# A change to a kernel

A Trainium2 kernel in raw Bass. Each change is traced through the code before it is run; then its result is given, and at the end why.

## The inputs

From the reference program:

~~~python
D_MODEL = 1024
BATCH = 1
SEQ = 256
DEPTH = 4
DEC_BATCH = 8
DEC_SEQ = 1
PAST_LEN = 2048
PAGE_SIZE = 128
N_MIXERS = 3
D_FF = 4 * D_MODEL
RMS_EPS = 1e-6
NEG_BIG = -1e30
GDN_HEADS = 8
GDN_DK = D_MODEL // GDN_HEADS
GDN_DV = D_MODEL // GDN_HEADS
GDN_KEY = GDN_HEADS * GDN_DK
GDN_VAL = GDN_HEADS * GDN_DV
GDN_CONV_CH = 2 * GDN_KEY + GDN_VAL
GDN_IN = GDN_CONV_CH + GDN_VAL + 2 * GDN_HEADS
CONV_W = 4
GDN_CHUNK = 64
ML_HEADS = 4
ML_DV = D_MODEL // ML_HEADS
ML_DK = ML_DV // 2
ML_IN = ML_HEADS * (2 * ML_DK + ML_DV) + D_MODEL + 2 * ML_HEADS
ML_CHUNK = 64
GATE_CAP = 15.0
RW_HEAD = 64
RW_HEADS = D_MODEL // RW_HEAD
RW_DECAY_LORA = 64
RW_A_LORA = 64
RW_GATE_LORA = 160
RW_GN_EPS = 64e-5
N_GDN_LAYERS = (DEPTH + 2) // 3
N_MLSTM_LAYERS = (DEPTH + 1) // 3
N_RWKV_LAYERS = DEPTH // 3
kernel_name = "hybrid_gdn_mlstm_rwkv7_decode_step"
~~~

The reference program's inputs, by name, type and shape:

~~~text
x_prompt: float32 [1, 256, 1024]
x_sample: float32 [8, 1, 1024]
state_gdn_conv: float32 [2, 8, 3, 3072]
state_gdn_S: float32 [2, 8, 8, 128, 128]
state_mlstm_C: float32 [1, 8, 4, 128, 256]
state_mlstm_n: float32 [1, 8, 4, 128]
state_mlstm_m: float32 [1, 8, 4]
state_rwkv_shift: float32 [1, 8, 1024]
state_rwkv_S: float32 [1, 8, 16, 64, 64]
norm_mix: float32 [4, 1024]
norm_ffn: float32 [4, 1024]
norm_final: float32 [1024]
gdn_w_in: float32 [2, 1024, 4112]
gdn_conv_w: float32 [2, 3072, 4]
gdn_a_log: float32 [2, 8]
gdn_dt_bias: float32 [2, 8]
gdn_norm_w: float32 [2, 128]
gdn_w_out: float32 [2, 1024, 1024]
ml_w_in: float32 [1, 1024, 3080]
ml_b_if: float32 [1, 8]
ml_norm_w: float32 [1, 1024]
ml_w_out: float32 [1, 1024, 1024]
rw_mu: float32 [1, 6, 1024]
rw_w_rkv: float32 [1, 3, 1024, 1024]
rw_w_o: float32 [1, 1024, 1024]
rw_w0: float32 [1, 1024]
rw_w1: float32 [1, 1024, 64]
rw_w2: float32 [1, 64, 1024]
rw_a0: float32 [1, 1024]
rw_a1: float32 [1, 1024, 64]
rw_a2: float32 [1, 64, 1024]
rw_g1: float32 [1, 1024, 160]
rw_g2: float32 [1, 160, 1024]
rw_k_k: float32 [1, 1024]
rw_k_a: float32 [1, 1024]
rw_r_k: float32 [1, 16, 64]
rw_lnx_w: float32 [1, 1024]
rw_lnx_b: float32 [1, 1024]
ffn_w1: float32 [4, 1024, 4096]
ffn_w2: float32 [4, 4096, 1024]
~~~

## The kernel

This version passes the check below. Parts that the changes do not touch are left out, as marked.

~~~python
import concourse.bass as bass
from concourse import mybir
from contextlib import ExitStack
import math
F32 = mybir.dt.float32
F32R = mybir.dt.float32r
ALU = mybir.AluOpType
ACT = mybir.ActivationFunctionType
AX = mybir.AxisListType
P = 128
D = 1024
KT = D // P
SEQ = 256
NS = 8
T = SEQ + NS
C = 128
FF = 4 * D
DEPTH = 4
GH = 8
MH = 4
RH = 16
UNIT = 256
UT = UNIT // P
# ... lines 24 to 26 left out
GATE_CAP = 15.0
HD = 64
# ... lines 29 to 33 left out
RW_LN_SHIFT = 10.0 * math.log(2.0)
# ... lines 35 to 40 stand in the diff
class Counts:
    def __init__(self):
        self.waited, self.given, self.handed = {}, {}, {}
        self.tiles = self.units = self.parts = 0
    def seen(self, sem, n=1):
        self.waited[sem] = self.waited.get(sem, 0) + n
        return self.waited[sem]
    def up(self, sem, n=1):
        self.given[sem] = self.given.get(sem, 0) + n
        return n
    def own(self, sem):
        return self.given.get(sem, 0)
    def expect(self, sem, n=1):
        self.handed[sem] = self.handed.get(sem, 0) + n
        return self.handed[sem]
def flat(ap, n):
    names = "abcd"[:len(ap.shape)]
    v = ap.rearrange(" ".join(names) + " -> (" + " ".join(names) + ")")
    return v.rearrange("(r n) -> r n", n=n)
def hybrid_trunk(nc, a, o):
    ctx = ExitStack()
    with ctx:
        place = {}
        def sb(name, shape):
            place[name] = nc.sbuf_base
            return ctx.enter_context(nc.sbuf_tensor(name, shape, F32))
        x = sb("x", [P, KT, T])
        hn = sb("hn", [P, KT, T])
        acts = sb("acts", [P, 8 * KT, T])
# ... lines 70 to 75 stand in the diff
        vec1 = sb("vec1", [P, P])
# ... lines 77 to 85 stand in the diff
        rows = sb("rows", [P, 5, T + NS])
        cols = sb("cols", [P, 4, 16])
        rstd = sb("rstd", [P, 2, T])
# ... lines 89 to 100 left out
        lnc = sb("lnc", [P, 2])
        glm = sb("glm", [P, 4 * GH])
# ... lines 103 to 108 stand in the diff
        X6, Z6, M6, PX6 = (tri[:, i].rearrange("p a (b c) -> p (a b) c", b=2) for i in range(4))
# ... lines 110 to 121 left out
        RG = rows[:, 2]
# ... lines 123 to 128 left out
        def semaphore(name):
            return ctx.enter_context(nc.semaphore(name))
# ... lines 131 to 138 left out
        ms_ev = semaphore("ms_ev")
# ... lines 140 to 159 left out
        gexp_ok = semaphore("gexp_ok")
        gln_ok = semaphore("gln_ok")
# ... lines 162 to 164 left out
        rstd_ok = semaphore("rstd_ok")
# ... lines 166 to 168 left out
        mln_ok = gexp_ok
# ... lines 170 to 173 left out
        mgate_ev = semaphore("mgate_ev")
        rk_ev = semaphore("rk_ev")
# ... lines 176 to 178 left out
        gabs_ok = semaphore("gabs_ok")
        os_ok = semaphore("os_ok")
# ... lines 181 to 184 left out
        mabs_ok = gabs_ok
        mbias_ok = os_ok
# ... lines 187 to 193 left out
        ar_ok = semaphore("ar_ok")
# ... lines 195 to 197 left out
        cum_ev = semaphore("cum_ev")
        dot_ev = semaphore("dot_ev")
# ... lines 200 to 204 left out
        hn_ok = semaphore("hn_ok")
# ... lines 206 to 210 left out
        shT_ev = semaphore("shT_ev")
# ... lines 212 to 214 left out
        conv_ev = cum_ev
        g_ok = ar_ok
        gate_ev = dot_ev
# ... lines 218 to 229 left out
        nT_ev = shT_ev
# ... lines 231 to 237 left out
        lin_rdy = semaphore("lin_rdy")
        whi_ok = semaphore("whi_ok")
        wlo_ok = semaphore("wlo_ok")
        hnh_ok = semaphore("hnh_ok")
        hnl_ok = semaphore("hnl_ok")
# ... lines 243 to 245 left out
        gn2_mm = semaphore("gn2_mm")
# ... lines 247 to 257 left out
        mgate_mm = gn2_mm
# ... lines 259 to 262 left out
        gate_mm = semaphore("gate_mm")
# ... lines 264 to 267 left out
        cum_mm = semaphore("cum_mm")
# ... lines 269 to 275 left out
        rg_mm = semaphore("rg_mm")
        shT_mm = semaphore("shT_mm")
        sw_mm = semaphore("sw_mm")
        vec_T = semaphore("vec_T")
        x_T = semaphore("x_T")
        conv_T = cum_mm
# ... lines 282 to 292 left out
        nT_mm = rg_mm
# ... lines 294 to 303 left out
        gp_in = semaphore("gp_in")
        consts = semaphore("consts")
        crow_in = semaphore("crow_in")
        lm_ok = semaphore("lm_ok")
        nrow_in = semaphore("nrow_in")
# ... lines 309 to 311 left out
        vec_in = semaphore("vec_in")
        wba_in = semaphore("wba_in")
# ... lines 314 to 360 left out
        ac_step = semaphore("ac_step")
        dv_step = semaphore("dv_step")
        po_step = semaphore("po_step")
        w_in = [semaphore(f"w_in{n}") for n in range(RING)]
        def A(i, n=1):
            return acts[:, 8 * i:8 * (i + n), :]
# ... lines 367 to 381 left out
        def rowbuf(i, nrow, ncol):
            return acts[0:nrow, 8 * i:, :].rearrange("p a b -> p (a b)")[:, 0:ncol]
        swin = rowbuf(7, P, 24 * NS * 4).rearrange("p (n s j) -> p n s j", n=24, s=NS)
        trif = tri[:].rearrange("p a m c -> p (a m c)")
        ml_read = trif[:, 4 * D:4 * D + MH * (2 * P + 1)].rearrange("p (h v) -> p h v", h=MH)
        nrow = trif[0:MH * NS, 4 * D + 1100:4 * D + 1100 + P]
        msm = trif[:, 4 * D + 1300:4 * D + 1940].rearrange("p (i n) -> p i n", n=MH * NS)
# ... lines 389 to 410 left out
        early = A(2).rearrange("p a b -> p (a b)")[:, 4 * T:8 * T]
# ... lines 412 to 459 left out
        def on(name, shape, base, tiles=0):
# ... lines 461 to 464 left out
        gdn_hi = on("gdn_hi", [P, KT, T], "acts", 4 * KT)
        mlstm_hi = on("mlstm_hi", [P, KT, T], "acts", 3 * KT)
        mixer_lo = on("mixer_lo", [P, KT, T], "hn")
        MVM, krow_m, vrow_m = (nc.alloc_sbuf_tensor_at(n, [P, w], F32R, offset=place["tri"] + 4 * at)
                               for n, w, at in (("mvm", NS * 2 * P, 0), ("krow_m", P, 3520), ("vrow_m", 2 * P, 3648)))
# ... lines 470 to 478 stand in the diff
        units, made = [], {lin_rdy: 0, w_part: 0, lo_mm: 0, wlo_ok: 0}
# ... lines 480 to 528 left out
        for n, (copies, _) in enumerate(units):
# ... lines 530 to 544 left out
        def _(sp):
# ... lines 546 to 568 left out
        def _(pe):
            count = Counts()
            last_read = {}
            def mm(out, lhsT, rhs, start=True, stop=True):
                return nc.tensor.matmul(out, lhsT, rhs, start=start, stop=stop)
# ... lines 574 to 581 stand in the diff
                    last = mm(ps[b][:, 0:T], ones[:], sq[:, 0, :], True, summed == KT)
                    count.seen(sq_ok, summed)
                for k in range(summed, KT):
                    pe.wait_ge(sq_ok, count.seen(sq_ok))
                    last = mm(ps[b][:, 0:T], ones[:], sq[:, k, :], k == 0, k == KT - 1)
                last.then_inc(ms_mm, count.up(ms_mm))
                last_read[b] = ms_ev, count.expect(ms_ev)
# ... lines 589 to 605 left out
            def split_linear(hi, lo, n_cols, evac, ready, kch=1, hooks=(), banks=8):
                for u in range(n_cols // UNIT):
                    for kc in range(kch):
                        for t in range(UT):
# ... lines 610 to 623 left out
                            else:
                                last.then_inc(lin_rdy, count.up(lin_rdy))
                                done = evac(UT * u + t) if banks < 8 else evac
# ... lines 627 to 633 left out
                    if kch > 1:
# ... lines 635 to 640 stand in the diff
                        pe.wait_ge(lm_ok, count.seen(lm_ok))
# ... lines 642 to 654 left out
                    for h in range(2):
# ... lines 656 to 660 left out
                        for m in range(8 * h, 8 * h + 8):
                            at = slice((m % 8) * HD, (m % 8 + 1) * HD)
# ... lines 663 to 671 left out
                        if (l, 2 + h) in fill:
# ... lines 673 to 695 stand in the diff
                    pe.wait_ge(*last_read[b])
# ... lines 697 to 700 left out
                def cumulate_decays():
# ... lines 702 to 712 left out
                def sum_squares():
                    pe.wait_ge(l2sq_ok, count.seen(l2sq_ok))
                    b = 6
                    pe.wait_ge(*last_read[b])
                    for h in range(GH):
                        hot = ehot[:, 31 - h:63 - h]
                        mm(ps[b][64:96, 0:T], hot, A(5, 2)[:, GH + h, :], h == 0, h == GH - 1)
                        mm(ps[b][96:128, 0:T], hot, A(5, 2)[:, h, :], h == 0, h == GH - 1)
                    pe.wait_ge(kqs_ok, count.seen(kqs_ok))
                    mm(ps[b][:, T:T + GH * NS], ones[:], qk_s).then_inc(sums_mm, count.up(sums_mm))
                    last_read[b] = smp_ok, count.expect(smp_ok)
# ... lines 724 to 744 left out
                def decay_exponents():
# ... lines 746 to 766 left out
                def grams():
# ... lines 768 to 774 stand in the diff
                    pe.wait_ge(st_in, count.seen(st_in, 16))
                    b = 6
                    pe.wait_ge(*last_read[b])
                    for g in range(2):
                        cut = slice(g * P, (g + 1) * P)
# ... lines 780 to 951 left out
# ... lines 952 to 973 stand in the diff
# ... lines 974 to 979 left out
                def cumulate_forget():
# ... lines 981 to 994 left out
                def sample_gates():
# ... lines 996 to 1006 left out
                def sample_rows():
# ... lines 1008 to 1039 left out
                def outer_pair(h, q):
# ... lines 1041 to 1047 stand in the diff
                osq0, mo0 = count.waited.get(osq_ok, 0), count.waited.get(mo_ok, 0)
                def sample_norm():
# ... lines 1050 to 1052 left out
                    sq = msm[:, 14:16].rearrange("p a (b s) -> p (a b) s", s=NS).rearrange("p (h r) s -> p h r s", r=2)
# ... lines 1054 to 1419 left out
            for k in range(KT):
# ... lines 1421 to 1423 left out
                tp(ps[b][:, SEQ:T], rowbuf(3, NS, D)[:, k * P:(k + 1) * P]).then_inc(x_T, count.up(x_T))
                last_read[b] = x_upd, count.expect(x_upd)
            pe.wait_ge(vec_in, count.seen(vec_in, 16 * VEC_LOADS))
# ... lines 1427 to 1440 stand in the diff
                for h in range(2):
# ... lines 1442 to 1448 left out
        def _(ac):
            count = Counts()
            def act(out, in_, f, bias=0.0, scale=1.0):
                return nc.scalar.activation(out, in_, f, bias=bias, scale=scale)
            def exp_ln_table():
                nc.scalar.preload_act_table_set("natural_log_exp_and_others")
            def c(i, n=P):
                return cst[0:n, i:i + 1]
            def rsqrt(out, tmp, in_, eps, scale, evac, done, exp_bias=None, power=-0.5):
                act(tmp, in_, ACT.Ln, bias=eps, scale=scale).then_inc(evac, count.up(evac))
# ... lines 1459 to 1471 stand in the diff
                if count.parts >= SPLITS:
                    used, value = parts[count.parts - SPLITS][2]
                    ac.wait_ge(used, value)
# ... lines 1475 to 1480 stand in the diff
                    act(hi[:, k, :], hn[:, k, :], ACT.Copy).then_inc(hnh_ok, count.up(hnh_ok))
            def out_projection(i):
                ac.wait_ge(lin_rdy, count.tiles + 1)
# ... lines 1484 to 1497 left out
            def mlp(i):
# ... lines 1499 to 1513 left out
                for n in range(FF // P - LEAD):
# ... lines 1515 to 1538 stand in the diff
                    if n < 16:
                        ac.wait_ge(ac_step, count.own(ac_step))
                        act(A(5, 2)[:, n, 0:SEQ], acts[:, n, 0:SEQ], ACT.Square)
                ac.wait_ge(cw_in, 16 * (j + 1))
                for n in range(32):
# ... lines 1544 to 1546 left out
                    if n < 24:
                        act(tail[:, n, :], src[:, SEQ - 3:T], ACT.Copy)
                        act(acts[:, n, 0:SEQ], src[:, 0:SEQ], ACT.Copy, scale=cw[:, n, 3:4]).then_inc(pre_ok, count.up(pre_ok))
                    else:
# ... lines 1551 to 1556 stand in the diff
                        ac.wait_ge(sconv_ok, count.seen(sconv_ok))
# ... lines 1558 to 1639 left out
                for n in range(6):
                    ac.wait_ge(tl_mm, count.seen(tl_mm))
                    act(rowbuf(5, 3 + NS, 3 * D)[:, n * 512:(n + 1) * 512], ps[TL_BANKS[n]][0:3 + NS, :], ACT.Copy).then_inc(
# ... lines 1643 to 1664 stand in the diff
                        ac.wait_ge(mkv_mm, count.seen(mkv_mm))
                        act(ml_srow, ps[6][:, 0:2 * P], ACT.Copy).then_inc(mkv_ev, count.up(mkv_ev))
                    ac.wait_ge(lin_rdy, count.tiles)
                    if n == 14:
                        ac.wait_ge(mrow_ok, count.seen(mrow_ok))
                        act(rows[0:MH, 3, SEQ:], rows[0:MH, 3, SEQ:], ACT.Exp)
                        act(rows[0:MH, 4, 0:T], rows[0:MH, 4, 0:T], ACT.Exp).then_inc(mrow_exp, count.up(mrow_exp))
                    act(acts[:, n, :], ps[(count.tiles - 1) % 4][:, 0:T], ACT.Copy if n < 16 else ACT.Sigmoid).then_inc(
# ... lines 1673 to 1678 stand in the diff
                    e = ml_e[:, h]
                    act(e[:, 1, :], ps[0][:, C:SEQ], ACT.Exp, bias=cols[:, 1, h:h + 1], scale=-1.0)
                    act(e[:, 0::2, :], e[:, 0::2, :], ACT.Exp, scale=-1.0).then_inc(mE_exp, count.up(mE_exp))
                    act(cols[:, 3, 2 * h:2 * h + 2], cols[:, 2, 2 * h:2 * h + 2], ACT.Exp).then_inc(
# ... lines 1683 to 1873 left out
            at = 0
            for w, n in ((a["norm_mix"], 32), (a["norm_ffn"], 32), (a["norm_final"], 8), (a["ml_norm_w"], 8), (a["rw_mu"], 48)):
                ac.dma_start(rowbuf(0, P, P)[at:at + n, :], flat(w, P)).then_inc(vec_in, 16)
                at += n
# ... lines 1878 to 1892 stand in the diff
                    ac.wait_ge(y_mm, count.seen(y_mm))
                    last = act(rowbuf(1 + t, n, D)[:, h * 512:(h + 1) * 512], ps[2 * t + h][0:n, :], ACT.Copy)
                    last.then_inc(y_ev, count.up(y_ev))
        @block.vector
        def _(dv):
            count = Counts()
            def tt(out, in0, in1, op):
                return nc.vector.tensor_tensor(out, in0, in1, op)
            def ts(out, in0, s0, op0, s1=None, op1=None):
                if op1 is None:
                    return nc.vector.tensor_scalar(out, in0, s0, None, op0)
                return nc.vector.tensor_scalar(out, in0, s0, s1, op0, op1)
            def stt(out, in0, s, op0, in1, op1):
# ... lines 1906 to 1917 stand in the diff
                tt(h1[:, n % 2, :], ps[(count.tiles - 1) % 8][:, 0:T], rstd[:, 1, :], ALU.mult).then_inc(dv_step, count.up(dv_step))
                dv.wait_ge(dv_step, count.own(dv_step))
                tt(x[:, n, :], x[:, n, :], h1[:, n % 2, :], ALU.add).then_inc(x_upd, count.up(x_upd))
# ... lines 1921 to 1924 left out
            def weight_lo():
                n, t, _, space = parts[count.parts]
                count.parts += 1
                dv.wait_ge(whi_ok, count.parts)
# ... lines 1929 to 1938 stand in the diff
                        dv.wait_ge(ml_out, prompt_stores(i))
                dv.wait_ge(hnh_ok, count.seen(hnh_ok))
                stt(hn_split[:, 1, k, :], x[:, k, :], vec1[:, V_FFN + KT * i + k:V_FFN + KT * i + k + 1], ALU.mult,
                    hn_split[:, 0, k, :], ALU.subtract).then_inc(hnl_ok, count.up(hnl_ok))
# ... lines 1943 to 1995 left out
            def gdn(j):
                def conv_states():
                    for h in range(2):
                        dv.wait_ge(conv_T, count.seen(conv_T))
# ... lines 2000 to 2031 stand in the diff
                    tt(swin[:, a0:a1], swin[:, a0:a1], bc(cw[:, a0:a1], NS, 2), ALU.mult).then_inc(dv_step, count.up(dv_step))
                    dv.wait_ge(dv_step, count.own(dv_step))
                    nc.vector.tensor_reduce(acts[:, a0:a1, SEQ:T], swin[:, a0:a1], AX.X, ALU.add).then_inc(
                        sconv_ok, count.up(sconv_ok))
                dv.wait_ge(cw_in, count.seen(cw_in, 16))
                for n in range(24):
                    dv.wait_ge(pre_ok, count.seen(pre_ok))
                    src = ps[n % 4]
                    for tap in range(3):
# ... lines 2041 to 2043 left out
                        if tap < 2:
                            last.then_inc(dv_step, count.up(dv_step))
# ... lines 2046 to 2051 stand in the diff
                    if n == 11:
                        dv.wait_ge(gc_mm, count.seen(gc_mm))
                        copy(RG[0:2 * GH, 0:SEQ], ps[5][0:2 * GH, 0:SEQ]).then_inc(dv_step, count.up(dv_step))
# ... lines 2055 to 2131 left out
                def sample_gates():
# ... lines 2133 to 2184 left out
                gate_columns(3)
# ... lines 2186 to 2198 stand in the diff
                ts(r[1][:, 0:T], r[1][:, 0:T], GATE_CAP, ALU.mult).then_inc(dv_step, count.up(dv_step))
# ... lines 2200 to 2205 stand in the diff
                dv.wait_ge(mg_ok, count.own(mg_ok))
                s = slice(SEQ, T)
# ... lines 2208 to 2210 left out
                tt(r[2][:, s], r[3][:, s], r[0][:, s], ALU.max).then_inc(dv_step, count.up(dv_step))
                dv.wait_ge(dv_step, count.own(dv_step))
                tt(r[3][:, s], r[3][:, s], r[2][:, s], ALU.subtract).then_inc(dv_step, count.up(dv_step))
# ... lines 2214 to 2220 stand in the diff
                for _ in range(5):
                    weight_lo()
# ... lines 2223 to 2574 left out
            dv.wait_ge(vec_T, count.seen(vec_T))
            copy(vec1[:], ps[0][:, 0:P])
# ... lines 2577 to 2583 stand in the diff
        @block.gpsimd
        def _(po):
            count = Counts()
            gp_ = nc.gpsimd
            def load(dst, src, done):
                po.dma_start(dst, src).then_inc(done, count.up(done, 16))
# ... lines 2590 to 2601 left out
            def masks():
# ... lines 2603 to 2624 left out
                def done(ins):
                    ins.then_inc(po_step, count.up(po_step))
                    po.wait_ge(po_step, count.own(po_step))
                for g, r in enumerate(halves):
                    at = slice(g * HD, (g + 1) * HD)
# ... lines 2630 to 2707 left out
            def sum_squares(sq, n):
                po.wait_ge(sq_ok, count.seen(sq_ok))
                for k in range(1, n):
                    po.wait_ge(sq_ok, count.seen(sq_ok))
                    if k > 1:
                        po.wait_ge(po_step, count.own(po_step))
                    last = gp_.tensor_tensor(sq[:, 0, :], sq[:, 0, :], sq[:, k, :], ALU.add)
                    if k < n - 1:
                        last.then_inc(po_step, count.up(po_step))
                last.then_inc(ssq_ok, count.up(ssq_ok))
                count.seen(sq_ok, KT - n)
            def load_gdn(i):
# ... lines 2720 to 2734 stand in the diff
                po.wait_ge(mrow_ok, count.seen(mrow_ok))
                load(o["m_p"][0, 0].rearrange("(h a) -> h a", a=1), rows[0:MH, 2, 0:1], ml_out)
# ... lines 2737 to 2742 left out
                for h in range(MH):
                    load(o["n_s"][0, :, h, :], nout[h * NS:(h + 1) * NS, :], ml_out)
                load(o["n_p"][0, 0], nout[32:36, :], ml_out)
# ... lines 2746 to 2757 stand in the diff
                po.wait_ge(ss_out, state_stores(0))
                load(st[:].rearrange("p (n r) v -> p n (r v)", r=2), a["state_mlstm_C"][0].rearrange("s h k v -> k (s h) v"), st_in)
            def rwkv(j):
# ... lines 2761 to 2793 left out
                for n in range(2):
# ... lines 2795 to 2801 stand in the diff
                for s in range(NS):
                    load(rS[:, :, s, :], a["state_rwkv_S"][0, s].rearrange("(q h) v k -> (h v) q k", h=2), rS_in)
            count.seen(sq_ok, KT)
            for i in range(DEPTH):
                (load_gdn, load_mlstm, load_rwkv)[i % 3](i)
                if i == 0:
# ... lines 2808 to 2814 stand in the diff
                dst = o["y_p"][0, t * P:(t + 1) * P, :] if t < 2 else o["y_s"][:, 0, :]
                load(dst, rowbuf(1 + t, n, D), y_out)
# ... lines 2817 to 2850 left out
~~~

## The check

Each version is built for the chip and then run in the instruction-level simulator with its race detector on. The run must end, and the outputs must be finite and agree with the reference within bounds. A version can fail by a data race, a semaphore race, a deadlock, NaN or inf, wrong values, a read of memory that it has not written, or a refusal by the build. The simulator fills memory that was never written with NaN and refuses most reads of bytes that still belong to an earlier tile. The race detector takes semaphore waits and drains, with what follows from them, as order. Queue order serves between TensorE's matmuls and transposes, except in the row-tile case below; on another engine it does not order a compute instruction's write after an earlier compute instruction's read, whatever the distance. It also counts as data races, when nothing orders them, two engines on one PSUM bank and 32-partition quadrant, reads included; two matmuls from different row tiles of one tiling mode into one bank and quadrant; and two Pool instructions in which different Q7 cores both read or both write the same 16 partitions, the cores being counted from each operand's start partition. A wait on an engine's compute instruction covers its earlier compute instructions. Most reads of SBUF or PSUM bytes last written under another tensor's name are refused, padding included.

## Change 1, to the kernel above

~~~diff
--- before.py
+++ after.py
@@ -35,6 +35,7 @@
 VEC_LOADS = 13
 SPLITS = 4
 LEAD = 3
+EARLY = 2
 V_MIX, V_FFN, V_FINAL, V_ML, V_MU = 0, 32, 64, 72, 80
 V_W0, V_A0, V_KK, V_KA, V_RK, V_LNW, V_LNB, V_GN = 0, 8, 16, 24, 32, 40, 48, 56
 ONE, EPS, QSCALE, RW_SHIFT, RW_EPS, ZERO = range(6)
@@ -70,6 +71,8 @@
         ring = sb("ring", [P, RING, KT, UNIT])
         st = sb("st", [P, 64, P])
         ident = sb("ident", [P, P])
+        wba = sb("wba", [P, KT, 2 * GH])
+        wb_hi = ctx.enter_context(nc.sbuf_tensor("wb_hi", [P, P], F32R))
         ones = sb("ones", [P, P])
         upper = sb("upper", [P, P])
         negm = sb("negm", [P, P])
@@ -77,9 +80,8 @@
         vec2 = sb("vec2", [P, 58])
         pair = sb("pair", [P, P])
         cst = sb("cst", [P, 6])
-        wba = sb("wba", [P, KT, 2 * GH])
         cw = sb("cw", [P, 24, 4])
-        gp = sb("gp", [GH, 4])
+        gates_p = sb("gp", [40, 4])
         tail = sb("tail", [P, 24, 3 + NS])
         tri = sb("tri", [P, 6, 8, P])
         vk = sb("vk", [P, 2, 8, P])
@@ -103,6 +105,7 @@
         gl = sb("gl", [P, 4 * GH])
         rep = sb("rep", [P, GH + 2])
         sel4 = sb("sel4", [P, P])
+        gp = gates_p[0:GH]
         ps = [ctx.enter_context(nc.psum_tensor(f"ps{i}", [P, 512], F32)) for i in range(8)]
         AT, X, Z, QK, M, PX = (tri[:, i] for i in range(6))
         halves = (slice(0, HD), slice(HD, P))
@@ -470,9 +473,13 @@
         MVS = nc.alloc_sbuf_tensor_at("mvs", [P, 2, D], F32R, offset=place["hn"])
         krow_r, vrow_r = (nc.alloc_sbuf_tensor_at(n, [P, 2 * P], F32R, offset=place["rows"] + 4 * (T + NS) * i)
                           for i, n in enumerate(("krow_r", "vrow_r")))
+        wb_lo = nc.alloc_sbuf_tensor_at("wb_lo", [P, P], F32R, offset=place["wba"])
+        wb_raw = wba[:].rearrange("p k n -> p (k n)")
+        def wb_cut(ap, n):
+            return ap.rearrange("p (a h) -> p a h", h=GH)[:, :, 0:n]
+        wb_at = wb_raw.rearrange("p (a q k h) -> p a q k h", a=2, q=2, k=4)
         hn_split = nc.alloc_sbuf_tensor_at("hn_split", [P, 2, KT, T], F32R, offset=place["tri"])
         h1_split = nc.alloc_sbuf_tensor_at("h1_split", [P, 2, FF // P, T], F32R, offset=place["acts"])
-        squares = trif[:, 0:KT * T].rearrange("p (k t) -> p k t", k=KT)
         relu = trif[:, 2 * KT * T:(2 * KT + 4) * T].rearrange("p (n t) -> p n t", n=4)
         h1 = trif[:, (2 * KT + 4) * T:(2 * KT + 6) * T].rearrange("p (n t) -> p n t", n=2)
         gdn_out = []
@@ -574,8 +581,7 @@
             def tp(out, in_):
                 n = in_.shape[0]
                 return nc.tensor.transpose(out, in_, ident[0:n, 0:n])
-            def norm(sq, summed=0):
-                b = 7
+            def norm(sq, summed=0, b=7):
                 pe.wait_ge(*last_read[b])
                 if summed:
                     pe.wait_ge(ssq_ok, count.seen(ssq_ok))
@@ -635,6 +641,15 @@
                         count.tiles += UT
                     if u in hooks:
                         hooks[u]()
+            def gate_products(hi, b, done):
+                pe.wait_ge(*last_read[b])
+                for k in range(KT):
+                    cut = slice(64 * (k // 4) + 8 * (k % 4), 64 * (k // 4) + 8 * (k % 4) + 40)
+                    out = ps[b][0:40, 0:T]
+                    mm(out, wb_hi[:, cut], hi[:, k, :], k == 0, False)
+                    mm(out, wb_hi[:, cut], mixer_lo[:, k, :], False, False)
+                    last = mm(out, wb_lo[:, cut], hi[:, k, :], False, k == KT - 1)
+                last.then_inc(done, count.up(done))
             def invert64(fill, x_, m_, z_, px_):
                 for l in range(LEVELS64):
                     for h in range(2):
@@ -673,23 +688,20 @@
                             fill[l, 2 + h]()
                 pe.wait_ge(Q_ev, count.seen(Q_ev))
             def gdn(j):
-                pe.wait_ge(crow_in, count.seen(crow_in, 16))
-                for h in range(2):
-                    b = 4 + h
-                    pe.wait_ge(*last_read[b])
-                    for n in range(12):
-                        last = tp(ps[b][:, 24 * n:24 * n + 24], rowbuf(4, 24, 3 * D)[:, (12 * h + n) * P:(12 * h + n + 1) * P])
-                    last.then_inc(conv_T, count.up(conv_T))
-                    last_read[b] = conv_ev, count.expect(conv_ev)
-                pe.wait_ge(wba_in, count.seen(wba_in, 16))
-                b = 6
-                pe.wait_ge(*last_read[b])
-                for k in range(KT):
-                    pe.wait_ge(hn_ok, count.seen(hn_ok))
-                    mm(ps[b][0:GH, 0:T], wba[:, k, GH:2 * GH], hn[:, k, :], k == 0, k == KT - 1)
-                    last = mm(ps[b][32:32 + GH, 0:T], wba[:, k, 0:GH], hn[:, k, :], k == 0, k == KT - 1)
-                last.then_inc(gate_mm, count.up(gate_mm))
-                last_read[b] = gate_ev, count.expect(gate_ev)
+                count.seen(hnl_ok)
+                count.seen(hn_ok, KT)
+                def gates():
+                    gate_products(gdn_hi, 6, gate_mm)
+                    last_read[6] = gate_ev, count.expect(gate_ev)
+                def conv_states():
+                    pe.wait_ge(crow_in, count.seen(crow_in, 16))
+                    for h in range(2):
+                        b = 4 + h
+                        pe.wait_ge(*last_read[b])
+                        for n in range(12):
+                            last = tp(ps[b][:, 24 * n:24 * n + 24], rowbuf(5, 24, 3 * D)[:, (12 * h + n) * P:(12 * h + n + 1) * P])
+                        last.then_inc(conv_T, count.up(conv_T))
+                        last_read[b] = conv_ev, count.expect(conv_ev)
                 def log_decays_to_columns():
                     pe.wait_ge(g_ok, count.seen(g_ok))
                     b = 4
@@ -768,7 +780,7 @@
                     gram(2, 0)
                     gram(3, 1)
                 split_linear(gdn_hi, mixer_lo, 4 * D, lambda n: taps_ok if n < 24 else gdn_ev, hnl_ok, banks=4,
-                             hooks={3: log_decays_to_columns, 5: cumulate_decays, 11: sum_squares, 13: decay_exponents,
+                             hooks={0.5: gates, 0: conv_states, 3: log_decays_to_columns, 5: cumulate_decays, 11: sum_squares, 13: decay_exponents,
                                     14: query_exponents, 15: grams})
                 def sample_products():
                     pe.wait_ge(smp_ok, count.seen(smp_ok))
@@ -952,22 +964,17 @@
                 pe.wait_ge(o_ok, count.seen(o_ok, 4))
                 linear(lambda k: A(4)[:, k, :], D, x_upd, None)
             def mlstm(j):
-                pe.wait_ge(wba_in, count.seen(wba_in, 16))
-                for g in range(2):
-                    b = g
-                    pe.wait_ge(*last_read[b])
-                    for k in range(KT):
-                        if g == 0:
-                            pe.wait_ge(hn_ok, count.seen(hn_ok))
-                        last = mm(ps[b][0:MH, 0:T], wba[:, k, MH * g:MH * (g + 1)], hn[:, k, :], k == 0, k == KT - 1)
-                    last.then_inc(mgate_mm, count.up(mgate_mm))
-                last_read[0] = mgate_ev, count.expect(mgate_ev)
-                last_read[1] = mgate_ev, count.expect(mgate_ev, 0)
-                pe.wait_ge(nrow_in, count.seen(nrow_in, 64))
-                b = 2
-                pe.wait_ge(*last_read[b])
-                tp(ps[b][:, 0:MH * NS], nrow).then_inc(nT_mm, count.up(nT_mm))
-                last_read[b] = nT_ev, count.expect(nT_ev)
+                count.seen(hnl_ok)
+                count.seen(hn_ok, KT)
+                def gates():
+                    gate_products(mlstm_hi, 4, mgate_mm)
+                    last_read[4] = mgate_ev, count.expect(mgate_ev)
+                def sample_normalisers():
+                    pe.wait_ge(nrow_in, count.seen(nrow_in, 64))
+                    b = 6
+                    pe.wait_ge(*last_read[b])
+                    tp(ps[b][:, 0:MH * NS], nrow).then_inc(nT_mm, count.up(nT_mm))
+                    last_read[b] = nT_ev, count.expect(nT_ev)
                 def gates_to_columns():
                     pe.wait_ge(mg_ok, count.seen(mg_ok))
                     b = 5
@@ -1041,7 +1048,7 @@
                     outer_products(h, q, 4 + q)
                     outer_products(h, q + 1, 5 + q)
                 split_linear(mlstm_hi, mixer_lo, 3 * D, lambda n: ml_ev, hnl_ok, banks=4,
-                             hooks={3: gates_to_columns, 5: cumulate_forget, 8.5: sample_gates, 8: sample_rows,
+                             hooks={0.5: gates, 0: sample_normalisers, 3: gates_to_columns, 5: cumulate_forget, 8.5: sample_gates, 8: sample_rows,
                                     9.5: sample_columns, 9: lambda: outer_pair(0, 0), 10.5: lambda: outer_pair(0, 2),
                                     10: lambda: outer_pair(1, 0), 11.5: lambda: outer_pair(1, 2)})
                 made_by = {}
@@ -1427,14 +1434,14 @@
             b = 0
             pe.wait_ge(*last_read[b])
             tp(ps[b][:, 0:P], rowbuf(0, P, P))
-            tp(ps[b][:, P:P + 58], rowbuf(6, 58, P)).then_inc(vec_T, count.up(vec_T))
+            tp(ps[b][:, P:P + 58], rowbuf(0, 58, 2 * P)[:, P:]).then_inc(vec_T, count.up(vec_T))
             last_read[b] = vec_ok, count.expect(vec_ok)
             for i in range(DEPTH):
-                norm(squares if i else A(7), KT - 2)
+                norm(hn if i else A(7), KT - 2, 1)
                 (gdn, mlstm, rwkv)[i % 3](i // 3)
                 split_linear(hn_split[:, 0], hn_split[:, 1], FF, relu_ev, hnl_ok, hooks={1: lambda: norm(A(7), KT)})
                 split_linear(h1_split[:, 0], h1_split[:, 1], D, x_upd, h1_ok, kch=4)
-            norm(squares, KT - 2)
+            norm(hn, KT - 2, 1)
             pe.wait_ge(hn_ok, count.seen(hn_ok, KT))
             for t in range(3):
                 n = P if t < 2 else NS
@@ -1459,13 +1466,21 @@
                 ac.wait_ge(evac, count.own(evac))
                 act(out, tmp, ACT.Exp, bias=exp_bias if exp_bias is not None else 0.0, scale=power).then_inc(
                     done, count.up(done))
-            def norm(sq):
+            def norm(sq, i, early=0):
+                if early:
+                    gate_weights_hi(MH if i == 1 else GH)
                 for k in range(KT):
+                    if early and k == KT - 1:
+                        ac.wait_ge(lin_rdy, count.tiles)
+                        weight_hi()
                     ac.wait_ge(x_upd, count.seen(x_upd))
                     act(sq[:, k, :], x[:, k, :], ACT.Square).then_inc(sq_ok, count.up(sq_ok))
-                exp_ln_table()
+                for _ in range(1, early):
+                    weight_hi()
+                if not i:
+                    exp_ln_table()
                 ac.wait_ge(ms_mm, count.seen(ms_mm))
-                rsqrt(rstd[:, 1, :], rstd[:, 0, :], ps[7][:, 0:T], c(EPS), 1.0 / D, ms_ev, rstd_ok)
+                rsqrt(rstd[:, 1, :], rstd[:, 0, :], ps[1][:, 0:T], c(EPS), 1.0 / D, ms_ev, rstd_ok)
             def weight_hi():
                 n, t, _, space = parts[count.parts]
                 ac.wait_ge(w_in[n % RING], 16 * wloads[n])
@@ -1475,6 +1490,9 @@
                 act(space[:, count.parts % SPLITS, 0], ring[:, n % RING, :, t * P:(t + 1) * P],
                     ACT.Copy).then_inc(whi_ok, count.up(whi_ok))
                 count.parts += 1
+            def gate_weights_hi(n):
+                ac.wait_ge(wba_in, count.seen(wba_in, 64))
+                act(wb_cut(wb_hi[:], n), wb_cut(wb_raw, n), ACT.Copy).then_inc(hnh_ok, count.up(hnh_ok))
             def mixer_hi(hi):
                 for k in range(KT):
                     ac.wait_ge(hn_ok, count.seen(hn_ok))
@@ -1515,24 +1533,24 @@
                     weight_hi()
                 count.tiles += KT
             def gdn(j):
-                first = LEAD if j else 1
-                for _ in range(first):
+                if not j:
                     weight_hi()
-                ac.wait_ge(gate_mm, count.seen(gate_mm))
+                    gate_weights_hi(GH)
                 mixer_hi(gdn_hi)
-                for _ in range(LEAD - first):
+                for _ in range(LEAD - (EARLY if j else 1)):
                     weight_hi()
-                ac.wait_ge(gp_in, count.seen(gp_in, 32))
-                act(gp[:, 2:3], gp[:, 0:1], ACT.Exp)
-                ac.wait_ge(gabs_ok, count.seen(gabs_ok))
-                gates = (slice(0, GH), slice(32, 32 + GH))
-                for r in gates:
-                    last = act(rows[r, 0, 0:T], rows[r, 1, 0:T], ACT.Exp, scale=-1.0)
-                last.then_inc(ac_step, count.up(ac_step))
-                ac.wait_ge(ac_step, count.own(ac_step))
-                for r in gates:
-                    last = act(rows[r, 0, 0:T], rows[r, 0, 0:T], ACT.Ln, bias=cst[r, ONE:ONE + 1])
-                last.then_inc(gln_ok, count.up(gln_ok))
+                def gate_logs():
+                    ac.wait_ge(gp_in, count.seen(gp_in, 32))
+                    act(gp[:, 2:3], gp[:, 0:1], ACT.Exp)
+                    ac.wait_ge(gabs_ok, count.seen(gabs_ok))
+                    gates = (slice(0, GH), slice(32, 32 + GH))
+                    for r in gates:
+                        last = act(rows[r, 0, 0:T], rows[r, 1, 0:T], ACT.Exp, scale=-1.0)
+                    last.then_inc(ac_step, count.up(ac_step))
+                    ac.wait_ge(ac_step, count.own(ac_step))
+                    for r in gates:
+                        last = act(rows[r, 0, 0:T], rows[r, 0, 0:T], ACT.Ln, bias=cst[r, ONE:ONE + 1])
+                    last.then_inc(gln_ok, count.up(gln_ok))
                 def silu_tile(n):
                     ac.wait_ge(taps_ok, count.seen(taps_ok))
                     act(acts[:, n, 0:SEQ], acts[:, n, 0:SEQ], ACT.Silu).then_inc(ac_step, count.up(ac_step))
@@ -1551,6 +1569,8 @@
                         act(acts[:, n, :], src[:, 0:T], ACT.Copy).then_inc(gdn_ev, count.up(gdn_ev))
                     if n < 32 - LEAD:
                         weight_hi()
+                    if n == 1:
+                        gate_logs()
                     if 2 <= n < 26:
                         silu_tile(n - 2)
                     if n == 19:
@@ -1643,22 +1663,25 @@
                         tl_ev, count.up(tl_ev))
                 out_projection(3 * j)
             def mlstm(j):
-                for _ in range(LEAD):
+                mixer_hi(mlstm_hi)
+                for _ in range(LEAD - EARLY):
                     weight_hi()
-                ac.wait_ge(mgate_mm, count.seen(mgate_mm, 2))
-                mixer_hi(mlstm_hi)
-                nc.scalar.preload_act_table_set("exp_and_others")
                 count.seen(gp_in, 32)
-                ac.wait_ge(mbias_ok, count.seen(mbias_ok))
-                act(rows[0:MH, 0, 0:T], ps[0][0:MH, 0:T], ACT.Tanh, bias=gp[0:MH, 2:3], scale=1.0 / GATE_CAP)
-                act(rows[0:MH, 1, 0:T], ps[1][0:MH, 0:T], ACT.Tanh, bias=gp[0:MH, 3:4], scale=1.0 / GATE_CAP).then_inc(
-                    mgate_ev, count.up(mgate_ev))
-                ac.wait_ge(mabs_ok, count.seen(mabs_ok))
-                exp_ln_table()
-                act(rows[0:MH, 2, 0:T], rows[0:MH, 2, 0:T], ACT.Exp, scale=-1.0).then_inc(ac_step, count.up(ac_step))
-                ac.wait_ge(ac_step, count.own(ac_step))
-                act(rows[0:MH, 2, 0:T], rows[0:MH, 2, 0:T], ACT.Ln, bias=c(ONE, MH)).then_inc(
-                    mln_ok, count.up(mln_ok))
+                def gate_caps():
+                    nc.scalar.preload_act_table_set("exp_and_others")
+                    ac.wait_ge(mbias_ok, count.seen(mbias_ok))
+                    ac.wait_ge(mgate_mm, count.seen(mgate_mm))
+                    for g in range(2):
+                        r = slice(32 * g, 32 * g + MH)
+                        last = act(rows[0:MH, g, 0:T], ps[4][r, 0:T], ACT.Tanh, bias=gates_p[r, 2 + g:3 + g], scale=1.0 / GATE_CAP)
+                    last.then_inc(mgate_ev, count.up(mgate_ev))
+                def gate_logs():
+                    exp_ln_table()
+                    ac.wait_ge(mabs_ok, count.seen(mabs_ok))
+                    act(rows[0:MH, 2, 0:T], rows[0:MH, 2, 0:T], ACT.Exp, scale=-1.0).then_inc(ac_step, count.up(ac_step))
+                    ac.wait_ge(ac_step, count.own(ac_step))
+                    act(rows[0:MH, 2, 0:T], rows[0:MH, 2, 0:T], ACT.Ln, bias=c(ONE, MH)).then_inc(
+                        mln_ok, count.up(mln_ok))
                 for n in range(24):
                     count.tiles += 1
                     if n == 18:
@@ -1673,6 +1696,10 @@
                         ml_ev, count.up(ml_ev))
                     if n < 24 - LEAD:
                         weight_hi()
+                    if n == 1:
+                        gate_caps()
+                    if n == 2:
+                        gate_logs()
                 exp_ln_table()
                 def weights_of(h):
                     ac.wait_ge(mE_ok, count.seen(mE_ok))
@@ -1878,15 +1905,15 @@
             at = 0
             for name, n in (("rw_w0", 8), ("rw_a0", 8), ("rw_k_k", 8), ("rw_k_a", 8), ("rw_r_k", 8), ("rw_lnx_w", 8),
                             ("rw_lnx_b", 8), ("gdn_norm_w", 2)):
-                ac.dma_start(rowbuf(6, 58, P)[at:at + n, :], flat(a[name], P)).then_inc(vec_in, 16)
+                ac.dma_start(rowbuf(0, 58, 2 * P)[:, P:][at:at + n, :], flat(a[name], P)).then_inc(vec_in, 16)
                 at += n
             for i in range(DEPTH):
-                norm(squares if i else A(7))
+                norm(hn if i else A(7), i, (0, EARLY, 0, EARLY)[i])
                 if i % 3 == 2:
                     count.seen(hn_ok, KT)
                 (gdn, mlstm, rwkv)[i % 3](i // 3)
                 mlp(i)
-            norm(squares)
+            norm(hn, DEPTH)
             for t in range(3):
                 n = P if t < 2 else NS
                 for h in range(2):
@@ -1906,12 +1933,20 @@
                 return nc.vector.scalar_tensor_tensor(out=out, in0=in0, scalar=s, in1=in1, op0=op0, op1=op1)
             def copy(out, in_):
                 return nc.vector.tensor_copy(out, in_)
-            def norm(g):
+            def norm(g, hi=None, first=False):
                 dv.wait_ge(rstd_ok, count.seen(rstd_ok))
                 dv.wait_ge(x_upd, count.own(x_upd))
                 for k in range(KT):
+                    if hi is not None and k > 1:
+                        mixer_lo_tile(hi, k - 2)
                     stt(hn[:, k, :], x[:, k, :], vec1[:, g + k:g + k + 1], ALU.mult, rstd[:, 1, :], ALU.mult).then_inc(
                         hn_ok, count.up(hn_ok))
+                    if first and k == 1:
+                        weight_lo()
+                        gate_weights_lo(GH)
+                if hi is not None:
+                    mixer_lo_tile(hi, KT - 2)
+                    mixer_lo_tile(hi, KT - 1)
             def scaled_residual_tile(n):
                 count.tiles += 1
                 dv.wait_ge(lin_rdy, count.tiles)
@@ -1929,10 +1964,12 @@
                 hi, lo = (space[:, (count.parts - 1) % SPLITS, i] for i in range(2))
                 tt(lo, ring[:, n % RING, :, t * P:(t + 1) * P], hi, ALU.subtract).then_inc(
                     wlo_ok, count.up(wlo_ok))
-            def mixer_lo_part(hi):
-                for k in range(KT):
-                    dv.wait_ge(hnh_ok, count.seen(hnh_ok))
-                    tt(mixer_lo[:, k, :], hn[:, k, :], hi[:, k, :], ALU.subtract).then_inc(hnl_ok, count.up(hnl_ok))
+            def gate_weights_lo(n):
+                dv.wait_ge(hnh_ok, count.seen(hnh_ok))
+                tt(wb_cut(wb_lo[:], n), wb_cut(wb_raw, n), wb_cut(wb_hi[:], n), ALU.subtract).then_inc(hnl_ok, count.up(hnl_ok))
+            def mixer_lo_tile(hi, k):
+                dv.wait_ge(hnh_ok, count.seen(hnh_ok))
+                tt(mixer_lo[:, k, :], hn[:, k, :], hi[:, k, :], ALU.subtract).then_inc(hnl_ok, count.up(hnl_ok))
             def split_lo(i, k):
                 if k == 0:
                     if i % 3 == 1:
@@ -2000,32 +2037,26 @@
                         copy(swin[:, 12 * h:12 * h + 12, :, 0:3],
                              ps[4 + h][:, 0:288].rearrange("p (n b j) -> p n b j", b=NS, j=3)).then_inc(
                                  conv_ev, count.up(conv_ev))
-                first = LEAD if j else 1
-                if j:
-                    conv_states()
-                for _ in range(first):
+                for _ in range(LEAD - (EARLY if j else 1)):
                     weight_lo()
-                dv.wait_ge(gate_mm, count.seen(gate_mm))
-                mixer_lo_part(gdn_hi)
-                for _ in range(LEAD - first):
-                    weight_lo()
-                if not j:
-                    conv_states()
-                dv.wait_ge(gp_in, count.seen(gp_in, 32))
                 ga, gb = slice(0, GH), slice(32, 32 + GH)
-                ts(rows[ga, 3, 0:T], ps[6][ga, 0:T], gp[:, 1:2], ALU.add)
-                ts(rows[gb, 3, 0:T], ps[6][gb, 0:T], -1.0, ALU.mult).then_inc(gate_ev, count.up(gate_ev))
-                dv.wait_ge(gate_ev, count.own(gate_ev))
-                for r in (ga, gb):
-                    last = stt(rows[r, 1, 0:T], rows[r, 3, 0:T], -1.0, ALU.mult, rows[r, 3, 0:T], ALU.max)
-                last.then_inc(gabs_ok, count.up(gabs_ok))
-                dv.wait_ge(gln_ok, count.seen(gln_ok))
-                for r in (ga, gb):
-                    last = stt(rows[r, 3, 0:T], rows[r, 3, 0:T], 0.0, ALU.max, rows[r, 0, 0:T], ALU.add)
-                last.then_inc(dv_step, count.up(dv_step))
-                dv.wait_ge(dv_step, count.own(dv_step))
-                ts(RG[ga, 0:T], rows[ga, 3, 0:T], gp[:, 2:3], ALU.mult, -1.0, ALU.mult)
-                ts(RG[gb, 0:T], rows[gb, 3, 0:T], -1.0, ALU.mult).then_inc(g_ok, count.up(g_ok))
+                def gates():
+                    dv.wait_ge(gp_in, count.seen(gp_in, 32))
+                    dv.wait_ge(gate_mm, count.seen(gate_mm))
+                    ts(rows[ga, 3, 0:T], ps[6][ga, 0:T], gp[:, 1:2], ALU.add)
+                    ts(rows[gb, 3, 0:T], ps[6][gb, 0:T], -1.0, ALU.mult).then_inc(gate_ev, count.up(gate_ev))
+                    dv.wait_ge(gate_ev, count.own(gate_ev))
+                    for r in (ga, gb):
+                        last = stt(rows[r, 1, 0:T], rows[r, 3, 0:T], -1.0, ALU.mult, rows[r, 3, 0:T], ALU.max)
+                    last.then_inc(gabs_ok, count.up(gabs_ok))
+                def log_decays():
+                    dv.wait_ge(gln_ok, count.seen(gln_ok))
+                    for r in (ga, gb):
+                        last = stt(rows[r, 3, 0:T], rows[r, 3, 0:T], 0.0, ALU.max, rows[r, 0, 0:T], ALU.add)
+                    last.then_inc(dv_step, count.up(dv_step))
+                    dv.wait_ge(dv_step, count.own(dv_step))
+                    ts(RG[ga, 0:T], rows[ga, 3, 0:T], gp[:, 2:3], ALU.mult, -1.0, ALU.mult)
+                    ts(RG[gb, 0:T], rows[gb, 3, 0:T], -1.0, ALU.mult).then_inc(g_ok, count.up(g_ok))
                 def sample_conv(a0, a1):
                     copy(swin[:, a0:a1, :, 3], tail[:, a0:a1, 3:]).then_inc(dv_step, count.up(dv_step))
                     dv.wait_ge(dv_step, count.own(dv_step))
@@ -2046,6 +2077,12 @@
                             dv.wait_ge(dv_step, count.own(dv_step))
                     last.then_inc(taps_ok, count.up(taps_ok))
                     weight_lo()
+                    if n == 0:
+                        gates()
+                    if n == 2:
+                        log_decays()
+                    if n == 4:
+                        conv_states()
                     if n == 7:
                         dv.wait_ge(gT_mm, count.seen(gT_mm))
                         copy(gcol[:, :, GH:2 * GH], ps[4][:, 0:16].rearrange("p (a n) -> p a n", a=2)).then_inc(gT_ev, count.up(gT_ev))
@@ -2186,13 +2223,17 @@
                 residual(3 * j)
             def mlstm(j):
                 dv.wait_ge(gp_in, count.seen(gp_in, 32))
-                ts(gp[0:MH, 2:4], gp[0:MH, 0:2], 1.0 / GATE_CAP, ALU.mult).then_inc(mbias_ok, count.up(mbias_ok))
-                for _ in range(LEAD):
+                for g in range(2):
+                    r = slice(32 * g, 32 * g + MH)
+                    last = ts(gates_p[r, 2 + g:3 + g], gates_p[r, g:g + 1], 1.0 / GATE_CAP, ALU.mult)
+                last.then_inc(mbias_ok, count.up(mbias_ok))
+                for _ in range(LEAD - EARLY):
                     weight_lo()
-                mixer_lo_part(mlstm_hi)
+                nc.vector.memset(trif[:, 2112:3136], 0.0)
+                weight_lo()
                 dv.wait_ge(nT_mm, count.seen(nT_mm))
-                copy(msm[:, 11], ps[2][:, 0:MH * NS]).then_inc(nT_ev, count.up(nT_ev))
-                nc.vector.memset(trif[:, 2112:3136], 0.0)
+                copy(msm[:, 11], ps[6][:, 0:MH * NS]).then_inc(nT_ev, count.up(nT_ev))
+                weight_lo()
                 r = [rows[0:MH, n, :] for n in range(5)]
                 dv.wait_ge(mgate_ev, count.seen(mgate_ev))
                 ts(r[0][:, 0:T], r[0][:, 0:T], GATE_CAP, ALU.mult)
@@ -2200,6 +2241,7 @@
                 dv.wait_ge(dv_step, count.own(dv_step))
                 stt(r[2][:, 0:T], r[1][:, 0:T], -1.0, ALU.mult, r[1][:, 0:T], ALU.max).then_inc(
                     mabs_ok, count.up(mabs_ok))
+                weight_lo()
                 dv.wait_ge(mln_ok, count.seen(mln_ok))
                 stt(r[1][:, 0:T], r[1][:, 0:T], 0.0, ALU.min, r[2][:, 0:T], ALU.subtract).then_inc(
                     mg_ok, count.up(mg_ok))
@@ -2214,7 +2256,7 @@
                 dv.wait_ge(dv_step, count.own(dv_step))
                 tt(r[3][:, T:T + NS], r[0][:, s], r[2][:, s], ALU.subtract)
                 ts(r[4][:, s], r[2][:, s], -1.0, ALU.mult)
-                for _ in range(6):
+                for _ in range(3):
                     weight_lo()
                 dv.wait_ge(mT_mm, count.seen(mT_mm))
                 copy(cols[:, 0, :], ps[5][:, 0:16]).then_inc(mT_ev, count.up(mT_ev))
@@ -2577,7 +2619,11 @@
             copy(vec2[:], ps[0][:, P:P + 58]).then_inc(vec_ok, count.up(vec_ok))
             dv.wait_ge(vec_ok, count.own(vec_ok))
             for i in range(DEPTH):
-                norm(V_MIX + KT * i)
+                if i % 2:
+                    for _ in range(EARLY):
+                        weight_lo()
+                    gate_weights_lo(MH if i == 1 else GH)
+                norm(V_MIX + KT * i, (gdn_hi, mlstm_hi, None)[i % 3], i == 0)
                 (gdn, mlstm, rwkv)[i % 3](i // 3)
                 mlp(i)
             norm(V_FINAL)
@@ -2720,15 +2766,18 @@
                 j = i // 3
                 if i:
                     po.wait_ge(x_upd, 16 * i)
-                load(wba[:], a["gdn_w_in"][j][:, 4 * D:].rearrange("(k p) n -> p k n", p=P), wba_in)
+                for q in range(2):
+                    for n in range(2):
+                        load(wb_at[:, n, q], a["gdn_w_in"][j][4 * P * n:4 * P * (n + 1), 4 * D + GH * (1 - q):4 * D + GH * (2 - q)].rearrange(
+                            "(k p) n -> p k n", p=P), wba_in)
                 load(gp[:, 0:1], a["gdn_a_log"][j].rearrange("(h a) -> h a", a=1), gp_in)
                 load(gp[:, 1:2], a["gdn_dt_bias"][j].rearrange("(h a) -> h a", a=1), gp_in)
                 load(cw[:], a["gdn_conv_w"][j].rearrange("(n p) t -> p n t", p=P), cw_in)
                 if i:
-                    sum_squares(squares, KT - 2)
+                    sum_squares(hn, KT - 2)
                     po.wait_ge(x_upd, 16 * i + KT)
                     po.wait_ge(ss_out, state_stores(i - 1))
-                load(rowbuf(4, 24, 3 * D), a["state_gdn_conv"][j].rearrange("b t c -> (b t) c"), crow_in)
+                load(rowbuf(5, 24, 3 * D), a["state_gdn_conv"][j].rearrange("b t c -> (b t) c"), crow_in)
                 if i:
                     load(st[:], a["state_gdn_S"][j].rearrange("s h k v -> k (s h) v"), st_in)
             def mlstm(j):
@@ -2746,12 +2795,15 @@
                 load(o["C_p"][0, 0].rearrange("h k v -> k h v"), ml_read[:, :, 0:2 * P], ml_out)
             def load_mlstm(i):
                 po.wait_ge(x_upd, 16 * i)
-                load(wba[:, :, 0:2 * MH], a["ml_w_in"][0][:, 3 * D:].rearrange("(k p) n -> p k n", p=P), wba_in)
+                for q in range(2):
+                    for n in range(2):
+                        load(wb_at[:, n, q, :, 0:MH], a["ml_w_in"][0][4 * P * n:4 * P * (n + 1), 3 * D + MH * q:3 * D + MH * (q + 1)].rearrange(
+                            "(k p) n -> p k n", p=P), wba_in)
                 for n in range(2):
-                    load(gp[0:MH, n:n + 1], a["ml_b_if"][0, n * MH:(n + 1) * MH].rearrange("(h a) -> h a", a=1), gp_in)
+                    load(gates_p[32 * n:32 * n + MH, n:n + 1], a["ml_b_if"][0, n * MH:(n + 1) * MH].rearrange("(h a) -> h a", a=1), gp_in)
                 for s in range(NS):
                     load(m0row[:, s:s + 1], a["state_mlstm_m"][0, s].rearrange("(h a) -> h a", a=1), m0_in)
-                sum_squares(squares, KT - 2)
+                sum_squares(hn, KT - 2)
                 po.wait_ge(x_upd, 16 * i + KT)
                 for h in range(MH):
                     load(nrow[h * NS:(h + 1) * NS, :], a["state_mlstm_n"][0, :, h, :], nrow_in)
@@ -2795,7 +2847,7 @@
                     po.wait_ge(s2T_ev, count.seen(s2T_ev, 1 if n else NP + 1))
                     load(o["rS_p"][0, 0, 8 * n:8 * n + 8].rearrange("(q h) v k -> (h v) q k", h=2), s2o, rp_out)
             def load_rwkv(i):
-                sum_squares(squares, KT - 2)
+                sum_squares(hn, KT - 2)
                 po.wait_ge(x_upd, 16 * i + KT)
                 load(shin, a["state_rwkv_shift"][0], shin_in)
                 po.wait_ge(sts_out, 16 * MH)
@@ -2808,7 +2860,7 @@
                     masks()
                 (gdn, mlstm, rwkv)[i % 3](i // 3)
                 sum_squares(A(7), KT)
-            sum_squares(squares, KT - 2)
+            sum_squares(hn, KT - 2)
             for t in range(3):
                 n = P if t < 2 else NS
                 po.wait_ge(y_ev, count.seen(y_ev, 2))
~~~

### Trace

1. Diff in order.
- `EARLY = 2`; `wba` moves beside `ident`; new `wb_hi` (128 F32R columns); `gp` becomes rows 0..7 of `gates_p` [40,4].
- `wb_lo` aliases `wba`; `wb_cut` and `wb_at` are views; `squares` goes, its role passes to `hn`.
- PE: `norm` takes a bank, 1 for the mixer norms; `gate_products` is new; gdn gates (bank 6), conv transposes (4, 5), mlstm gates (bank 4) and normalisers (bank 6) become hooks 0.5 and 0; `crow` moves to `rowbuf(5)`, late vectors to `rowbuf(0)` columns 128..255.
- ACT: early weight splits inside `norm`, `gate_weights_hi`, gate work moved into the tile loops, fewer table preloads.
- DVE: `mixer_lo_tile` inside `norm`, `gate_weights_lo`, gate work and `conv_states` inside the loop, weight splits redistributed.
- Pool: four gate-weight DMAs, bias rows at 0 and 32, sums over `hn`.

2. Gate weight layout. `(a q k h)` puts a column at 64a + 32q + 8k + h. The cut starts at 64(k//4) + 8(k%4) and is 40 wide. k=0: 0..39; k=3: 24..63; k=7: 88..127, inside 128. Output rows 0..7 meet q=0 and rows 32..39 meet q=1. For gdn, q=0 loads `4*D + GH` onward, which matches the old `wba[:, k, GH:2 * GH]` on rows 0..7. For mlstm q=0 is the first MH columns, as old g=0. Rows 8..31 are unused products.

3. Are the 40 columns always written, under the right name? Layer 0 fills all 128 columns of `wb_hi` and `wb_lo` (n=GH). Layer 1 loads h=0..3 into `wba`, copies those to `wb_hi` and rewrites those as `wb_lo`; h=4..7 still carry `wb_lo` from layer 0. Layer 3 refills all. `tt(wb_cut(wb_lo...), wb_cut(wb_raw...), ...)` is elementwise in place. Names close.

4. Who orders the reload of `wba`? Pool waits `x_upd, 16 * i`, which comes from DVE after the output projection's `lin_rdy`, later on PE than the gate products. `wba_in` is 4×16 = 64 per split layer, waited by ACT as 64, 128, 192. No increment of a later layer can precede an earlier wait. The removed PE waits on `wba_in` are replaced by ACT's wait, then `hnh_ok`, DVE, `hnl_ok`.

5. Counts of `hnh_ok` and `hnl_ok`. Layer 0: ACT raises 1 for gates, then 8; DVE does `gate_weights_lo` after k=1, before `mixer_lo_tile(hi, 0)` at k=2: same order. Layers 1 and 3: ACT raises the gate count at the head of `norm`, DVE consumes it before its own `norm`. PE does `count.seen(hnl_ok)` once and then the linear waits for eight more; those waits cover `wb_lo`, and through it `wb_hi`. Rwkv passes `hi=None`. Counts agree.

6. Is `mixer_lo` over `hn` safe now that it is interleaved? At k=7 DVE writes hn[7] after `mixer_lo_tile(hi, 5)`; tiles are disjoint. Each tile waits `hnh_ok`, so ACT has read hn[k] and DVE's own write of it (via `hn_ok`) is complete. The old PE gate reads of `hn` are gone.

7. Squares in `hn`. ACT writes sq[k] after the down projection's `x_upd` k, after every PE read of `mixer_lo` in the previous layer. They are written, summed by Pool and read by PE all under `hn`. DVE overwrites only after `rstd_ok`, which follows `ms_mm`, which follows `ssq_ok` and the PE reads. Any use of `hn` by rwkv's or the states' DMAs lies in left-out lines.

8. Bank 1. PE waits `last_read[1]`, writes, sets it to `ms_ev`; ACT reads `ps[1]` and raises `ms_ev`. The MLP hook keeps `b=7`. ACT's MLP half is left out, but its bank is not altered.

9. `crow` at tiles 40..51 against ACT's `A(5, 2)[:, n, 0:SEQ]`: silu_tile(0) at n=2 writes tile 40. PE's transposes are in hook 0, after tiles 0 and 1 by the hook numbering; at n=2 ACT handles tile 2, whose `lin_rdy` comes after them in PE order. ACT's wait at the head of the loop falls in left-out lines, but reading tile 2's bank needs it. `gdn_hi` occupies tiles 32..39: disjoint. The late vectors left tile 48 for tile 0, words 128..255 of 264, clear of words 0..127; tp takes [58,128]. Closed.

10. Does the gdn loop deadlock? Splits before the loop: layer 0 has 1+2, layer 3 has 2+1, on both engines. DVE n=0: `pre_ok`, `weight_lo` (part 3, made by ACT at n=0 once tile 0 has used part 0), then `gates` on `gate_mm`, hook 0.5, needing no later DVE work. ACT n=1: `weight_hi` before `gate_logs`, which needs `gabs_ok` from DVE n=0. DVE n=2 needs `gln_ok`, raised by ACT at n=1. DVE n=4 needs `conv_T` from hook 0. Hook 3 needs `g_ok` (n=2) and `conv_ev` (n=4). No cycle.

11. The mlstm loop. DVE: 2 early + 1, memset, #4, `nT_mm`, #5, `mgate_ev`, `mabs_ok`, #6, `mln_ok`, then 3: nine, as 3+6 before. #4 needs ACT n=0; `nT_mm` is hook 0; #5 is ACT n=1 ahead of `gate_caps`; #6 is ACT n=2 ahead of `gate_logs`, and `mabs_ok` precedes #6 on DVE. Hook 3 follows tile 7, which needs split #8, issued before `mT_mm` is awaited. The loop runs on.

12. Early splits. ACT at k=7 waits `lin_rdy, count.tiles`, the last down tile, before `weight_hi`; PE has then finished reading `h1_split` and the old parts. DVE raises that tile's `x_upd` before its early `weight_lo`, so no circular wait. Where `space` lies for each unit is left out.

13. Biases. `gates_p[32:36, 1:2]` is loaded, scaled into column 3 and read as bias beside `ps[4][32:36]`. Two `gp_in` loads give 32. Input and bias start at 32, output at 0; the Trainium skill does not say this is barred for ScalarE. `mgate_mm` is raised once and seen once; bank 4 is released by `mgate_ev`. Hidden waiters on its alias `gn2_mm` cannot be checked.

14. Tables. Dropped preloads leave Ln and Exp after an MLP; the Trainium skill's ScalarE page says the back end places a load before every activation needing one. Silu after Ln already had no printed preload.

15. Space grows by 512 bytes for `wb_hi`; the total cannot be formed.

16. Weighing: no failure follows from the printed lines. The riskiest new access is the `crow` read under A(5,2), closed by hook 0 preceding tile 2's `lin_rdy`; next is `squares` in `hn`, closed by `x_upd`. The residue is in left-out spaces and stores. The forecast is a pass.

Verdict before the run: it passes the check (chance of passing: 76 in 100).

### Result

The version passed the check. It also gave the right result on a Trainium2 chip.

## Why change 1 passed

A near version failed with a data race:

~~~text
RaceCondition: Single-core race (core 0)
WRITE(gdn_hi_52) without proper synchronization with prior op WRITE(acts) that updates crow_in to 16, but this WRITE only waited on crow_in >= 0. The prior op is SDMA packets on SWDGE queue 0 (qPoolDynamic) engines 0,1,2,3,4,5,6,7,8,9,10,11 (#7 on engine 0).
Prior Instruction I-21459 :  PL DMACopy out=[dt.float32@acts_set+8448:[[16896, 24], [1, 3072]]] in=[dt.float32@in_state_gdn_conv_dram_set:[[3072, 24], [1, 3072]]] queue=qPoolDynamic mode=Copy oob_is_err=True cce_op=AluOpType.bypass single_packet=False ant_dge_precooked=False  update:S[crow_in]+=16
[cut]
~~~

From that version to this one (the hunks that bear on the fault; 9 others are left out):

~~~diff
--- before.py
+++ after.py
@@ -697,5 +700,5 @@
                         pe.wait_ge(*last_read[b])
                         for n in range(12):
-                            last = tp(ps[b][:, 24 * n:24 * n + 24], rowbuf(4, 24, 3 * D)[:, (12 * h + n) * P:(12 * h + n + 1) * P])
+                            last = tp(ps[b][:, 24 * n:24 * n + 24], rowbuf(5, 24, 3 * D)[:, (12 * h + n) * P:(12 * h + n + 1) * P])
                         last.then_inc(conv_T, count.up(conv_T))
                         last_read[b] = conv_ev, count.expect(conv_ev)
@@ -1431,5 +1435,5 @@
             pe.wait_ge(*last_read[b])
             tp(ps[b][:, 0:P], rowbuf(0, P, P))
-            tp(ps[b][:, P:P + 58], rowbuf(6, 58, P)).then_inc(vec_T, count.up(vec_T))
+            tp(ps[b][:, P:P + 58], rowbuf(0, 58, 2 * P)[:, P:]).then_inc(vec_T, count.up(vec_T))
             last_read[b] = vec_ok, count.expect(vec_ok)
             for i in range(DEPTH):
@@ -1902,5 +1906,5 @@
             for name, n in (("rw_w0", 8), ("rw_a0", 8), ("rw_k_k", 8), ("rw_k_a", 8), ("rw_r_k", 8), ("rw_lnx_w", 8),
                             ("rw_lnx_b", 8), ("gdn_norm_w", 2)):
-                ac.dma_start(rowbuf(6, 58, P)[at:at + n, :], flat(a[name], P)).then_inc(vec_in, 16)
+                ac.dma_start(rowbuf(0, 58, 2 * P)[:, P:][at:at + n, :], flat(a[name], P)).then_inc(vec_in, 16)
                 at += n
             for i in range(DEPTH):
@@ -2774,5 +2778,5 @@
                     po.wait_ge(x_upd, 16 * i + KT)
                     po.wait_ge(ss_out, state_stores(i - 1))
-                load(rowbuf(4, 24, 3 * D), a["state_gdn_conv"][j].rearrange("b t c -> (b t) c"), crow_in)
+                load(rowbuf(5, 24, 3 * D), a["state_gdn_conv"][j].rearrange("b t c -> (b t) c"), crow_in)
                 if i:
                     load(st[:], a["state_gdn_S"][j].rearrange("s h k v -> k (s h) v"), st_in)
~~~

The risk lies in where `crow` lands. `gdn_hi` sits in `acts` at tiles 32 to 39, and ACT's `mixer_hi(gdn_hi)` writes it with no `gate_mm` wait any more. In the earlier kernel that wait protected it: PE waited `crow_in` and transposed before the gate matmuls that raised `gate_mm`.

The near version kept `rowbuf(4, 24, 3 * D)`. Its message shows the load at `acts_set+8448`, 32 × 264, for 3072 elements per row: tiles 32 to 43, covering all of `gdn_hi` on 24 partitions. It names the pair: the write of `gdn_hi` against `crow_in`'s DMA, with the writer at `crow_in >= 0`. The rule, from the message and the check, is that only semaphore waits and drains, with what follows from them, order a DMA write before another engine's write.

`rowbuf(5, ...)` moves the load to tiles 40 to 51. The first printed later write there is ACT's Square of tile 40, at n = 2. PE's `conv_states`, which waits `crow_in`, is hook 0, ahead of tile 2, whose bank ACT drains at n = 2; that `lin_rdy` wait is left out.

Tiles 40 to 51 include tile 48, where the late vectors stood. They now use tile 0, words 128 to 255. That the old place would have clashed with the moved load is not run.

The trace in hindsight. The forecast was right. Step 9 decided it: `crow` at tiles 40 to 51, `gdn_hi` at 32 to 39, the vectors off tile 48, and hook 0 ahead of tile 2's `lin_rdy`. 3072 / 264 is just under 12 tiles, so its range holds. It did not mention that the dropped `gate_mm` wait had ordered `gdn_hi` behind `crow_in`. Step 9's wait, step 7's other uses of `hn`, step 12's `space` and step 13's alias waiters rested on left-out lines. The pass settles these for this run, and the chip run gave the right result with the ScalarE operands of step 13 and the table loads of step 14.

To carry over. When a producer's wait is removed so that it can start sooner, list every DMA buffer that shares bytes with what it writes, and check that another wait chain still covers each, both at its old place and at any place it is moved to.
